# A change to a kernel

A Trainium2 kernel in raw Bass. Each change is traced through the code before it is run; then its result is given, and at the end why.

## The inputs

From the reference program:

~~~python
D_MODEL = 1024
BATCH = 1
SEQ = 256
DEPTH = 2
N_HEADS = 16
HEAD_DIM = D_MODEL // N_HEADS
N_MIXERS = 2
DILATED_GROUPS = ((128, 1), (512, 4), (2048, 16))
N_DIL_GROUPS = len(DILATED_GROUPS)
N_KV_HEADS = 4
Q_PER_KV = N_HEADS // N_KV_HEADS
Q_BLOCK = 128
GRID_W = 64
ROPE_THETA = 10000.0
D_FF = (7 * D_MODEL) // 2
N_EXPERTS = 8
TOP_K = 2
N_MOD = 6
EPS = 1e-6
NEG_INF = -1e30
kernel_name = 'hybrid_dilated_axial_moe_encoder'
_drawn_inputs = setup_inputs
def setup_inputs(seed: int = 0) -> dict:
    key = jax.random.key(seed)
    ks = jax.random.split(key, 18)
    f32 = jnp.float32
    D = D_MODEL
    def nrm(k, shape, fan_in):
        return jax.random.normal(k, shape, f32) * (fan_in ** -0.5)
    return {
        'x': jax.random.normal(ks[0], (BATCH, SEQ, D), f32),
        'c': jax.random.normal(ks[1], (BATCH, D), f32),
        'mod_w': nrm(ks[2], (DEPTH, D, N_MOD * D), D),
        'mod_b': 0.02 * jax.random.normal(ks[3], (DEPTH, N_MOD * D), f32),
        'norm_g': 1.0 + 0.02 * jax.random.normal(ks[4], (DEPTH, 4, D), f32),
        'l0_w_in': nrm(ks[5], (D, N_DIL_GROUPS * 3 * D), D),
        'l0_w_out': nrm(ks[6], (D, D), D),
        'l0_ffn_w_gate': nrm(ks[7], (D, D_FF), D),
        'l0_ffn_w_up': nrm(ks[8], (D, D_FF), D),
        'l0_ffn_w_down': nrm(ks[9], (D_FF, D), D_FF),
        'l1_w_in': nrm(ks[10], (D, D + 2 * N_KV_HEADS * HEAD_DIM), D),
        'l1_q_norm_g': 1.0 + 0.02 * jax.random.normal(ks[11], (HEAD_DIM,), f32),
        'l1_k_norm_g': 1.0 + 0.02 * jax.random.normal(ks[12], (HEAD_DIM,), f32),
        'l1_w_out': nrm(ks[13], (D, D), D),
        'l1_router_w': nrm(ks[14], (D, N_EXPERTS), D),
        'l1_exp_w_gate': nrm(ks[15], (N_EXPERTS, D, D_FF), D),
        'l1_exp_w_up': nrm(ks[16], (N_EXPERTS, D, D_FF), D),
        'l1_exp_w_down': nrm(ks[17], (N_EXPERTS, D_FF, D), D_FF),
    }
def setup_inputs(seed=0):
    import zlib
    import numpy as np
    out = dict(_drawn_inputs(seed))
    spreads = {}
    factors = {'l1_q_norm_g': 3.654, 'l1_k_norm_g': 3.653}
    for name, (base, spread) in spreads.items():
        noise = np.random.default_rng([zlib.crc32(name.encode()), seed]).standard_normal(out[name].shape)
        drawn = base * np.exp(spread * noise) if base else spread * noise
        out[name] = __import__('jax').numpy.asarray(drawn.astype(out[name].dtype))
    for name, factor in factors.items():
        out[name] = (out[name] * factor).astype(out[name].dtype)
    return out
~~~

## The kernel

This version passes the check below. Parts that the changes do not touch are left out, as marked.

~~~python
from contextlib import ExitStack
import numpy as np
import concourse.bass as bass
from concourse import mybir
F32 = mybir.dt.float32
F32R = mybir.dt.float32r
BF16 = mybir.dt.bfloat16
I32 = mybir.dt.int32
ALU = mybir.AluOpType
ACT = mybir.ActivationFunctionType
AX = mybir.AxisListType.X
DGE_RING = 3072
# ... lines 13 to 19 left out
P = 128
D = 1024
T = 256
NT = T // P
KC = D // P
# ... lines 25 to 31 left out
NE = 8
# ... lines 33 to 35 left out
EPS = 1e-6
BIG = 1e30
BANK = 512
RAW = 6
FIRST = 10
SPL = 3
MRAW = 4
TILE = 2048
M_QKV = 0
N_QKV_HALF = NG * 3 * 2
M_WO0 = M_QKV + 2 * N_QKV_HALF
M_FFN = M_WO0 + 4
NHALF = FF // 256
M_IN1 = M_FFN + 3 * NHALF
N_IN1 = 6
V_FFN = 6
M_WO1 = M_IN1 + N_IN1
# ... lines 53 to 106 left out
    for tt in range(NT):
# ... lines 108 to 124 left out
def build(nc, dram, out):
    ctx = ExitStack()
    with ctx:
        def sb(name, shape, dt=F32):
            return ctx.enter_context(nc.sbuf_tensor(name, shape, dt))
        def sem(name):
            return ctx.enter_context(nc.semaphore(name))
# ... lines 132 to 137 left out
        xo = sb("xo", [P, NT, D])
# ... lines 139 to 147 left out
        acol = sb("acol", [P, 4, KC])
        gcol = sb("gcol", [P, 4, KC])
        ss = sb("ss", [P, 8, NT])
        rms = sb("rms", [P, 8, NT])
        rstd = sb("rstd", [P, 8, NT])
# ... lines 153 to 156 left out
        ht = arena[:, 0:KC * T].rearrange("p (k t) -> p k t", k=KC)
# ... lines 158 to 175 left out
        hhi = sb("hhi", [P, BANK], F32R)
        hlo = sb("hlo", [P, BANK], F32R)
# ... lines 178 to 185 left out
        hhb = sb("hhb", [P, 4, P], F32R)
# ... lines 187 to 195 left out
        rt = arena[:, 8960:9600]
        rw = sb("rw", [P, KC, NE])
# ... lines 198 to 203 stand in the diff
        den = sb("den", [P, 32])
        rden = sb("rden", [P, 32])
        R = {name: 16 * n for n, name in enumerate((
            "L", "eq", "cand", "oh1", "l2", "oh2", "mask", "gate", "rank", "tmp", "tmp2", "gt2", "pair"))}
# ... lines 208 to 223 left out
        ps = ctx.enter_context(nc.psum_tensor("ps", [P, 8 * BANK], F32))
        def bank(b, a=0, z=BANK):
            return ps[:, b * BANK + a:b * BANK + z]
# ... lines 227 to 230 left out
        zeroed = sem("zeroed")
# ... lines 232 to 241 left out
        mcol_done = sem("mcol_done")
        turned = sem("turned")
        cols = sem("cols")
        c_act = sem("c_act")
        sq_done = sem("sq_done")
        rs_done = sem("rs_done")
        sqrt_done = sem("sqrt_done")
        hroot = sem("hroot")
        acol_done = sem("acol_done")
        xn_done = sem("xn_done")
        xT_done = sem("xT_done")
        ht_done = sem("ht_done")
        htv_done = sem("htv_done")
# ... lines 255 to 262 left out
        x_new = sem("x_new")
# ... lines 264 to 312 left out
        def shift_of(k):
            return mcol[:, (k // 2) * 6 + (k % 2) * 3, :]
# ... lines 315 to 320 left out
            return vcol[:, at:at + KC]
        first_slots = [raw[SPL + i // 2][:, i % 2 * D:i % 2 * D + D] for i in range(2 * SPL)] + [m[:, :] for m in mraw]
# ... lines 323 to 329 stand in the diff
        @block.sync
        def _(sp):
# ... lines 332 to 340 left out
            def qkv_group(half, g, rr, tiles=range(6)):
                for n in range(3):
                    for c in range(2):
                        if n * 2 + c not in tiles:
                            continue
                        fetch(M_QKV + n * 2 + c, rr, columns(w_in, half * 512 + g * 3 * D + n * D + c * 256),
# ... lines 347 to 440 left out
            for c in range(4):
                sp.wait_ge(x_new, 7 + c // 2)
# ... lines 443 to 447 left out
        def _(pool):
            def fetch_vector(layer, v):
                for kc in range(KC):
                    waits(pool, mod_used, 48 * layer + 8 * v + kc - MRAW + 1)
                    src = dram["mod_w"][layer, kc * P:(kc + 1) * P, bass.ds(v * D, D)]
# ... lines 453 to 463 left out
        def _(act):
            def high(s, rr=0):
                act.wait_ge(landed[s % RAW], 16 * (s // RAW + 1) + 16 * rr)
                waits(act, hi_used, s - SPL + 1 + 6 * rr)
                waits(act, lo_done, s - SPL + 1 + 6 * rr)
                act.activation(whi[s % SPL][:, :], raw[s % RAW][:, :], ACT.Copy).then_inc(hi_done, 1)
            def squares(c, srcs, wait_for=None):
                act.activation(warm[:, :], ones[:, 0:1], ACT.Sqrt)
# ... lines 472 to 492 stand in the diff
                            act.wait_ge(htv_done, 2 * k + q - 1)
                        act.activation(ahi[:, 2 * q:2 * q + 2, :], ht[:, 2 * q:2 * q + 2, :],
                                       ACT.Copy).then_inc(ahi_done, 1)
            def gate_row(k):
                act.wait_ge(gbp_done, k + 1)
                act.activation(gb[:, :], ps[:, 4 * BANK:6 * BANK], ACT.Copy).then_inc(gb_done, 1)
# ... lines 499 to 504 left out
                act.dma_start(gq[:, n, :], dram[name].rearrange("(a d) -> a d", a=1).broadcast_to([P, DH]))\
                   .then_inc(setup, 16)
# ... lines 507 to 512 stand in the diff
            high(0)
            modulated(0)
            for s in range(1, SPL):
                high(s)
# ... lines 517 to 519 left out
            for half in range(2):
                for k in range(N_QKV_HALF):
# ... lines 522 to 524 left out
                    if n == 0:
                        ins = act.activation(QT[:, g, 2 * c:2 * c + 2, :], src, ACT.Copy, scale=float(DH) ** -0.5)
# ... lines 527 to 532 left out
                    high(k + SPL, 3 * half)
# ... lines 534 to 536 left out
                for t in range(12):
                    if t < 8:
                        act.wait_ge(nm_done, 8 * half + t + 1)
                        for r in range(2):
                            ins = act.activation(SB[t % 3][:, r, :], SB[t % 3][:, r, :], ACT.Exp,
                                                 bias=nm[:, 2 * t + r:2 * t + r + 1],
                                                 accum_out=den[:, 2 * t + r:2 * t + r + 1])
                        ins.then_inc(e_done, 1)
                    if 2 <= t <= 9:
                        u = t - 2
                        act.wait_ge(pt_done, 8 * half + u + 1)
                        act.activation(PT[:, u % 2, :, :].rearrange("p r k -> p (r k)"), ps[:, 4 * BANK:6 * BANK],
                                       ACT.Copy).then_inc(pte_a, 1)
                    if t >= 5 and t % 2:
                        jp = (t - 5) // 2
                        act.wait_ge(pv_done, 8 * half + 2 * jp + 2)
                        act.activation(oT[:, bass.ds(half * 4 + jp, 1), :].rearrange("p a t -> p (a t)"),
                                       bank(6 + jp % 2, 0, T), ACT.Copy).then_inc(o_done, 1)
            def mixer_out(at, m, sub, pairs):
                for q in range(2, 4):
                    turned_high(q, pairs - 6 + 2 * q)
                for j in range(3):
# ... lines 559 to 565 stand in the diff
            def before_channel(sub):
                squares(2 + 2 * sub, [xs[:, tt, :] for tt in range(NT)], [(x_new, 2 * sub + tt + 1) for tt in range(NT)])
# ... lines 568 to 573 stand in the diff
                act.activation(sgl, bank(4), ACT.Silu).then_inc(silu_done, 1)
            def hidden_high(f):
# ... lines 576 to 581 left out
            def dense_step(f, s, rr):
                dense_high(f - 1, s + 6 * rr)
                silu(f, s + 1 + 6 * rr)
                high(s + SPL, rr)
                high(s + 1 + SPL, rr)
                high(s + 2 + SPL, rr)
            silu(0, M_FFN + 1)
            high(M_FFN + SPL)
            high(M_FFN + 1 + SPL)
            with act.Fori(0, (NHALF - 2) // 4) as i:
                for k in range(4):
                    dense_step(4 * i + k + 1, M_FFN + 2 + 3 * k, 2 * i)
            dense_step(NHALF - 1, M_FFN + 3 * NHALF - 4, 0)
# ... lines 595 to 603 stand in the diff
                    if k:
                        act.wait_ge(rope, 2 + (k - 1) * ROPE_TILE)
                    act.activation(t2[:, 0].rearrange("p t h d -> p (t h d)"), bank(k % 2), ACT.Square)
                act.activation(qkv[:, :, k * 256:k * 256 + 256], bank(k % 2).rearrange("p (t c) -> p t c", t=NT),
                               ACT.Copy).then_inc(in1_evac, 1)
                high(M_IN1 + k + SPL)
                if k < 5:
                    act.wait_ge(rope, 3 + k * ROPE_TILE)
                    act.activation(hs1[:, 0, k], hs1[:, 1, k], ACT.Sqrt).then_inc(hroot, 1)
            for q in range(6):
                act.wait_ge(pt_done, 16 + q + 1)
                src = bank(4 + q % 2)
                if q < 4:
                    ins = act.activation(QT1[:, 2 * q:2 * q + 2, :], src, ACT.Copy, scale=float(DH) ** -0.5)
# ... lines 618 to 620 left out
            for t in range(20):
                if t < 16:
                    u = t
                    act.wait_ge(nm_done, 16 + u + 1)
                    for r in range(2):
                        ins = act.activation(P1[:, u % 3, r * T:r * T + T], bank(2 * (u % 2) + r, 0, T), ACT.Exp,
                                             bias=nm[:, 2 * u + r:2 * u + r + 1],
# ... lines 628 to 631 left out
                if t >= 5 and t % 2:
                    i = (t - 5) // 2
                    act.wait_ge(pv_done, 16 + 2 * i + 2)
                    act.activation(oT[:, i, :], bank(6 + i % 2, 0, T), ACT.Copy).then_inc(o_done, 1)
# ... lines 636 to 641 stand in the diff
                act.wait_ge(gath, unit)
                waits(act, glo_done, earlier)
                for kc in range(KC):
                    ins = act.activation(dst[:, kc, :], ps[:, b * BANK + kc * n:b * BANK + (kc + 1) * n], ACT.Identity,
                                         bias=shift_of(3)[:, kc:kc + 1], scale=acol[:, 3, kc:kc + 1])
# ... lines 647 to 661 left out
            def step(q, i, before, rr=0, tiles=6, aside=None, early=None, left=None):
                s, kind = tile_of(q, i), PASSES[q]
                high(s + SPL, rr)
                if left is not None:
                    act.wait_ge(w_used, s)
                    act.activation(ye, ps[:, 0:2 * BANK], ACT.Copy).then_inc(ye_done, 1)
# ... lines 668 to 694 left out
            def expert_pass(q, p=0, final=False):
# ... lines 696 to 709 left out
                act.activation(ye, ps[:, 0:2 * BANK], ACT.Copy).then_inc(ye_done, 1)
# ... lines 711 to 723 left out
            act.activation(ye, ps[:, 0:2 * BANK], ACT.Copy).then_inc(ye_done, 1)
# ... lines 725 to 732 left out
        def _(pe):
# ... lines 734 to 758 left out
            def columns_by_tokens(b, s, rr=0, stage=None):
                ready(s, rr)
                for c in range(2):
                    for kc in range(KC):
                        if stage is not None and c == 0 and kc % 2 == 0:
                            pe.wait_ge(alo_done, 4 * stage + kc // 2 + 1)
# ... lines 765 to 784 stand in the diff
                for kc in range(KC):
                    ins = pe.matmul(bank(b, kc, kc + 1), acc[:, kc * P:(kc + 1) * P], ones[:, 0:1], start=True, stop=True)
                ins.then_inc(colsum, 1)
            def spread_gate(sub):
                pe.wait_ge(dg_done, sub + 1)
                for kc in range(KC):
                    ins = pe.matmul(ps[:, 4 * BANK + kc * P:4 * BANK + (kc + 1) * P], ones, dg[:, kc * P:(kc + 1) * P],
                                    start=True, stop=True)
                ins.then_inc(gbp_done, 1)
            def idle_products(b, events, n=4):
                for s, value in events:
                    pe.wait_ge(s, value)
                    for _ in range(n):
                        pe.matmul(bank(b), zb[:, :], zb[:, :].unsqueeze(1).broadcast_to([P, BANK // P, P]),
                                  start=True, stop=True, skip_group_check=True)
            def through_boundary(sub):
# ... lines 801 to 814 stand in the diff
            def out_part(k, m, sub, j, tt):
                if tt == 0:
                    pe.wait_ge(alo_done, 4 * k + j + 1)
                    ready(m + j)
                    if j == 3:
                        spread_gate(sub)
                for n in range(2):
                    for kk in range(2):
                        kc = 2 * j + kk
                        ins = products(bank(2 * tt + n), act_T(kc, tt * P, tt * P + P),
                                       weights(m + j, kk * D + n * BANK, kk * D + n * BANK + BANK),
# ... lines 826 to 830 left out
            def mixer_out(k, m, sub, done):
                for part in range(done, 4 * NT):
                    out_part(k, m, sub, part // NT, part % NT)
# ... lines 834 to 854 left out
            for half in range(2):
# ... lines 856 to 880 left out
                for t in range(11):
# ... lines 882 to 898 left out
                    if t >= 3:
# ... lines 900 to 903 left out
                        if u == 2:
                            pe.wait_ge(mcol_done, 2 * half + 4)
                        for c, (kt, g) in enumerate(((0, 0), (1, 0), (tt, 1), (tt, 2))):
                            for r in range(2):
                                j = 2 * jp + r
                                ins = pe.matmul(ps[64 * r:64 * r + DH, (6 + jp % 2) * BANK + tt * P:
                                                   (6 + jp % 2) * BANK + tt * P + P],
                                                V0[:, kt, g, j * DH:j * DH + DH], PT[:, u % 2, r, c * P:c * P + P],
                                                start=(c == 0), stop=(c == 3))
                        ins.then_inc(pv_done, 1)
                    if t == 8:
# ... lines 915 to 921 stand in the diff
            def hidden_T(f):
                pe.wait_ge(h_ready, f + 1)
# ... lines 924 to 926 left out
            def down_tile(f, s, rr, last=False):
                pe.wait_ge(hlo_done, f + 1)
                ready(s, rr)
                for tt in range(NT):
                    for n in range(2):
                        for k in range(2):
                            fc = 2 * k + tt
                            ins = products(bank(2 * tt + n), (hhi[:, fc * P:fc * P + P], hlo[:, fc * P:fc * P + P]),
                                           weights(s, k * D + n * BANK, k * D + n * BANK + BANK), False, last and k == 1,
# ... lines 936 to 939 left out
            def dense_step(f, s, rr, V=None):
# ... lines 941 to 943 left out
                columns_by_tokens(5, s + 1, rr)
                down_tile(f - 1, s + 2, rr)
# ... lines 946 to 953 stand in the diff
                for k in range(4):
                    dense_step(4 * i + k + 1, M_FFN + 2 + 3 * k, 2 * i, V_FFN + 2 * i + k // 2 if k % 2 else None)
            dense_step(NHALF - 1, M_FFN + 3 * NHALF - 4, 0)
            pe.wait_ge(h_ready, NHALF)
# ... lines 958 to 965 stand in the diff
                tokens_by_columns(k % 2, M_IN1 + k, 0, 3 if k == 0 else None)
            idle_products(6, [(rope, ROPE_END - n) for n in (9, 7, 5, 3, 1)], 3)
# ... lines 968 to 977 left out
            def scores(u):
# ... lines 979 to 983 left out
                for r in range(2):
                    ins = pe.matmul(bank(2 * (u % 2) + r, 0, T), QT1[64 * r:64 * r + 64, i, tt * P:tt * P + P],
# ... lines 986 to 988 left out
            for t in range(19):
# ... lines 990 to 999 left out
                if t >= 16:
                    out_part(4, M_WO1, 2, (t - 16) // NT, (t - 16) % NT)
                if t < 15:
                    scores(t + 1)
                if t >= 3:
# ... lines 1005 to 1008 left out
                    for r in range(2):
                        for tk in range(NT):
                            at = D + NKV * DH + i // 2 * DH
                            ins = pe.matmul(ps[64 * r:64 * r + DH, (6 + i % 2) * BANK + tt * P:
                                               (6 + i % 2) * BANK + tt * P + P],
# ... lines 1014 to 1016 left out
            mixer_out(4, M_WO1, 2, 3)
            through_boundary(2)
# ... lines 1019 to 1030 stand in the diff
            pe.wait_ge(route, R_CHOSEN)
            mask = [rt[:, R["mask"] + tt * NE:R["mask"] + tt * NE + NE] for tt in range(NT)]
            for at, first, second in ((0, ones, ones), (NE, upper, None), (2 * NE, ones, upper)):
                pe.matmul(bank(5, at, at + NE), first, mask[0], start=True, stop=second is None)
                if second is not None:
                    ins = pe.matmul(bank(5, at, at + NE), second, mask[1], start=False, stop=True)
            ins.then_inc(counted, 1)
            def gather_block(sel, n, b):
                for kc in range(KC):
                    for tt in range(NT):
                        ins = pe.matmul(ps[:, b * BANK + kc * n:b * BANK + (kc + 1) * n], xo[:, tt, kc * P:(kc + 1) * P],
# ... lines 1042 to 1063 left out
            def expert_tiles(q, ba, bb, s, rr, between=None):
                for k in range(2):
                    if k and between:
                        between()
                    high, low = [], []
# ... lines 1069 to 1086 left out
            def downs(q, i, s, rr, after=None):
# ... lines 1088 to 1092 left out
                if wide:
                    pe.wait_ge(gb_copied, steps_b(*after) + 1)
                    pe.wait_ge(ub_copied, steps_b(*after) + 1)
                for k in range(2):
                    high, low = [], []
# ... lines 1098 to 1209 left out
        def _(dve):
            def low(s, rr=0):
                dve.wait_ge(hi_done, s + 1 + 6 * rr)
                waits(dve, w_used, s - SPL + 1 + 6 * rr)
                dve.tensor_tensor(wlo[s % SPL][:, :], raw[s % RAW][:, :], whi[s % SPL][:, :].bitcast(F32),
                                  ALU.subtract).then_inc(lo_done, 1)
            def mod_tile(V, kc):
# ... lines 1217 to 1224 left out
                if kc == 0:
                    waits(dve, colsum, V)
                    dve.tensor_scalar(acc[:, :], src, c, None, ALU.mult).then_inc(mod_used, 1)
                else:
                    dve.wait_ge(mod_used, 8 * V + kc)
                    dve.scalar_tensor_tensor(acc[:, :], src, c, acc[:, :], ALU.mult, ALU.add).then_inc(mod_used, 1)
            def mod_store(V, b=7):
# ... lines 1232 to 1250 stand in the diff
                dve.wait_ge(acol_done, k + 1)
                for q in (2, 3):
                    dve.wait_ge(xT_done, 4 * k + q + 1)
                    for j in range(2):
                        kc = 2 * q + j
                        ins = dve.tensor_scalar(ht[:, kc, :], bank(turned_bank(k, q), j * T, j * T + T),
                                                acol[:, k, kc:kc + 1], shift_of(k)[:, kc:kc + 1], ALU.mult, ALU.add)
                    ins.then_inc(htv_done, 1)
            def low_stationary(k):
                for q in range(4):
                    dve.wait_ge(ahi_done, 4 * k + q + 1)
                    dve.tensor_tensor(alo[:, 2 * q:2 * q + 2, :], ht[:, 2 * q:2 * q + 2, :],
                                      ahi[:, 2 * q:2 * q + 2, :].bitcast(F32), ALU.subtract).then_inc(alo_done, 1)
            def diagonals(sub):
                dve.wait_ge(mcol_done, sub // 2 * 6 + sub % 2 * 3 + 3)
                dve.tensor_tensor(gcol[:, sub, :], gate_of(sub), norm_of(sub, 1), ALU.mult).then_inc(gcol_done, 1)
                dve.wait_ge(gcol_done, sub + 1)
                for kc in range(KC):
# ... lines 1269 to 1283 stand in the diff
                mod_tile(0, kc)
            dve.wait_ge(turned, 1)
            dve.tensor_copy(vcol[:, 0:64], bank(4, 0, 64))
            dve.tensor_copy(bcol[:, :], bank(4, 128, 224)).then_inc(cols, 1)
            dve.wait_ge(cols, 1)
            mod_store(0)
            for kc in range(KC):
# ... lines 1291 to 1293 left out
                if kc == 3:
                    low(0)
            mod_store(1)
            modulation(0)
            modulated(0)
            low_stationary(0)
            for s in range(1, SPL):
                low(s)
# ... lines 1302 to 1305 left out
            for half in range(2):
# ... lines 1307 to 1315 left out
                dve.tensor_scalar(cst[:, C_DIST:NCONST], cst[:, C_DIST:NCONST], 1.0 / 16, None,
                                  ALU.mult).then_inc(dist_ok, 1)
# ... lines 1318 to 1321 left out
                for t in range(9):
                    if t < 8:
# ... lines 1324 to 1328 left out
                        for r in range(2):
                            dve.scalar_tensor_tensor(SB[u % 3][:, r, :], cst[:, at:at + SEEN], -slope(2 * jp + r),
                                                     bank(2 * (u % 2) + r), ALU.mult, ALU.add).then_inc(sb_done, 1)
# ... lines 1332 to 1335 left out
                    if t >= 1:
                        u = t - 1
                        dve.wait_ge(e_done, 8 * half + u + 1)
                        dve.reciprocal(rden[:, 2 * u:2 * u + 2], den[:, 2 * u:2 * u + 2]).then_inc(rd_done, 1)
                        dve.wait_ge(rd_done, 8 * half + u + 1)
                        for r in range(2):
                            ins = dve.tensor_scalar(SB[u % 3][:, r, :], SB[u % 3][:, r, :],
                                                    rden[:, 2 * u + r:2 * u + r + 1], None, ALU.mult)
                        ins.then_inc(pn_done, 1)
            def mixer_out(k, m, c, sub):
                for q in range(2, 4):
                    turned_low(k, q)
                diagonals(sub)
# ... lines 1349 to 1361 stand in the diff
                dve.wait_ge(w_used, used)
                dve.tensor_tensor(hsb, sgl, bank(5), ALU.mult).then_inc(h_ready, 1)
# ... lines 1364 to 1366 left out
            def dense_step(f, s, rr, V=None, between=()):
                low(s + SPL, rr)
# ... lines 1369 to 1373 left out
                low(s + 1 + SPL, rr)
                for k in between[2:4]:
                    mod_tile(V, k)
                low(s + 2 + SPL, rr)
                for k in between[4:]:
                    mod_tile(V, k)
            low(M_FFN + SPL)
            hidden(0, M_FFN + 2)
            low(M_FFN + 1 + SPL)
            with dve.Fori(0, (NHALF - 2) // 4) as i:
                for k in range(4):
                    V = V_FFN + 2 * i + k // 2
                    dense_step(4 * i + k + 1, M_FFN + 2 + 3 * k, 2 * i, V, range(6, KC) if k % 2 else range(6))
                    if k % 2:
# ... lines 1388 to 1400 stand in the diff
                ins.then_inc(rope, 1)
                dve.wait_ge(rope, step[0])
            for tt in range(NT):
                for n in range(2):
# ... lines 1405 to 1407 left out
                    dve.tensor_tensor(cg[:, tt, n, :], gq[:, n, :], cst[:, C_COS + tt * DH:C_COS + tt * DH + DH], ALU.mult)
                    for c in range(2):
                        ins = dve.tensor_tensor(so[:, :, c, :], g[:, :, 1 - c, :], sn[:, :, c, :], ALU.mult)
            chain(ins)
            for k in range(N_IN1):
                if k < 5:
# ... lines 1414 to 1416 left out
                    chain(dve.tensor_reduce(hs1[:, 2, k], t2[:, 0], AX, ALU.add))
                    chain(dve.tensor_scalar(hs1[:, 1, k], hs1[:, 2, k], 1.0 / DH, EPS, ALU.mult, ALU.add))
                low(M_IN1 + k + SPL)
                if k < 5:
                    dve.wait_ge(hroot, k + 1)
                    chain(dve.reciprocal(hs1[:, 2, k], hs1[:, 0, k]))
# ... lines 1423 to 1434 left out
                    else:
                        dst = t1[:, :, D:D + 2 * NKV * DH].rearrange("p t (h c d) -> p t h c d", h=NKV, c=2)
                        for c in range(2):
                            ins = dve.tensor_tensor(dst[:, :, :, c, :], qk, t2[:, 1], ALU.add)
                        chain(ins)
            assert step[0] == ROPE_END, step
            for t in range(19):
                if t < 16:
                    u = t
                    dve.wait_ge(s_done, 16 + u + 1)
                    src = ps[:, 2 * (u % 2) * BANK:2 * (u % 2) * BANK + 2 * BANK].rearrange("p (r c) -> p r c", r=2)
                    dve.tensor_reduce(nm[:, 2 * u:2 * u + 2], src[:, :, 0:T], AX, ALU.max, negate=True).then_inc(nm_done, 1)
                if 1 <= t <= 16:
                    u = t - 1
                    dve.wait_ge(e_done, 16 + u + 1)
                    dve.reciprocal(rden[:, 2 * u:2 * u + 2], den[:, 2 * u:2 * u + 2]).then_inc(rd_done, 1)
                    dve.wait_ge(rd_done, 16 + u + 1)
                    for r in range(2):
                        pr = P1[:, u % 3, r * T:r * T + T]
                        ins = dve.tensor_scalar(pr, pr, rden[:, 2 * u + r:2 * u + r + 1], None, ALU.mult)
                    ins.then_inc(pn_done, 1)
                if 2 <= t <= 17:
                    u = t - 2
                    dve.wait_ge(pt_done, 22 + u + 1)
# ... lines 1459 to 1469 stand in the diff
                    ins = dve.tensor_scalar(Selb[:, tt, :], iota[:, 0:HP], v[tt], None, ALU.is_equal)
                ins.then_inc(sel_done, 1)
            made = [0]
            def routing(ins):
                made[0] += 1
                ins.then_inc(route, 1)
                dve.wait_ge(route, made[0])
            def r3(name):
                return rt[:, R[name]:R[name] + 16].rearrange("p (t e) -> p t e", t=NT)
            def per_tile(at):
                return rt[:, at:at + 2]
            def spread(v):
                return v.unsqueeze(2).broadcast_to([P, NT, NE])
            def over_tiles(v):
# ... lines 1484 to 1490 stand in the diff
                routing(dve.tensor_tensor(r3("cand"), r3("eq"), over_tiles(desc), ALU.mult))
                routing(dve.tensor_reduce(per_tile(fx), r3("cand"), AX, ALU.max))
                routing(dve.tensor_tensor(r3(oh), over_tiles(desc), spread(per_tile(fx)), ALU.is_equal))
                if oh == "oh1":
                    routing(dve.scalar_tensor_tensor(rt[:, R["l2"]:R["l2"] + 16], rt[:, R["oh1"]:R["oh1"] + 16], -BIG,
                                                     rt[:, R["L"]:R["L"] + 16], ALU.mult, ALU.add))
            routing(dve.tensor_tensor(r3("mask"), r3("oh1"), r3("oh2"), ALU.add))
# ... lines 1498 to 1500 left out
            dve.wait_ge(counted, 1)
            routing(dve.scalar_tensor_tensor(rt[:, R["rank"]:R["rank"] + 16], bank(5, NE, 3 * NE), 1.0,
# ... lines 1503 to 1508 stand in the diff
            def by_place(v):
                return v.unsqueeze(1).broadcast_to([P, NE, NE])
            def square(v):
                return v.rearrange("p (a e) -> p a e", a=NE)
            def tiled(v, n=NE):
                return v.rearrange("p (t q) -> p t q", t=NT)
            def routing_gates():
                dve.wait_ge(e_gate, 1)
                routing(dve.tensor_scalar(per_tile(R_G2), per_tile(R_E), 1.0, None, ALU.add))
                routing(dve.reciprocal(per_tile(R_G1), per_tile(R_G2)))
                routing(dve.tensor_tensor(per_tile(R_G2), per_tile(R_E), per_tile(R_G1), ALU.mult))
                routing(dve.tensor_tensor(r3("gate"), r3("oh1"), spread(per_tile(R_G1)), ALU.mult))
                routing(dve.tensor_tensor(r3("gt2"), r3("oh2"), spread(per_tile(R_G2)), ALU.mult))
                routing(dve.tensor_tensor(r3("gate"), r3("gate"), r3("gt2"), ALU.add))
            def routing_order():
                routing(dve.scalar_tensor_tensor(key, bank(5, 0, NE), float(NE), desc, ALU.mult, ALU.add))
                routing(dve.memset(key[:, 0:1], -1.0))
                routing(dve.tensor_tensor(square(above), by_place(key),
                                          key.unsqueeze(2).broadcast_to([P, NE, NE]), ALU.is_gt))
                routing(dve.tensor_reduce(place, square(above), AX, ALU.add))
# ... lines 1529 to 1532 left out
                dve.tensor_copy(ids[0:1, 0:NE], idf[0:1, 0:NE]).then_inc(routed, 1)
# ... lines 1534 to 1558 left out
            def routing_extra():
# ... lines 1560 to 1570 left out
                dve.tensor_copy(ids[0:1, NE:LOOPS + 1], idf[0:1, NE:LOOPS + 1]).then_inc(routed, 1)
# ... lines 1572 to 1584 left out
            def add_scattered(q, tt, b, p=0):
                u = q - 2 + p
                dve.wait_ge(y_add, 1 + 4 * u + 2 * tt)
                for n in range(2):
                    dve.wait_ge(scat, 4 * u + 2 * tt + n + 1)
                    part_y = yacc[:, tt, n * BANK:n * BANK + BANK]
                    dve.tensor_tensor(part_y, part_y, bank(b + n), ALU.add).then_inc(y_add, 1)
# ... lines 1592 to 1652 left out
            def step(q, i, before, p=0, tiles=6, aside=None, post=None):
                s, kind, rr = tile_of(q, i), PASSES[q], NF * p
                if before is not None and has_b(PASSES[before[0]]):
# ... lines 1656 to 1658 left out
                    dve.tensor_tensor(sb_h.rearrange("p f t -> p (f t)"), sb_s, bank(7, 4 * HP, 8 * HP),
                                      ALU.mult).then_inc(hb_done, 1)
# ... lines 1661 to 1748 left out
~~~

## The check

Each version is built for the chip and then run in the instruction-level simulator with its race detector on. The run must end, and the outputs must be finite and agree with the reference within bounds. A version can fail by a data race, a semaphore race, a deadlock, NaN or inf, wrong values, a read of memory that it has not written, or a refusal by the build. The simulator fills memory that was never written with NaN and refuses most reads of bytes that still belong to an earlier tile.

## Change 1, to the kernel above

~~~diff
--- before.py
+++ after.py
@@ -198,6 +198,7 @@
         tab = sb("tab", [P, NEXTRA + 3, 4])
         cur = sb("cur", [P, 8])
         warm = sb("warm", [P, 1])
+        eps = sb("eps", [P, 1])
         idf = sb("idf", [P, 16])
         ids = sb("ids", [1, 16], I32)
         nm = sb("nm", [P, 32])
@@ -323,7 +324,7 @@
         def first_at(m):
             return m if m < FIRST else m - FIRST
         def turned_bank(k, q):
-            return q if k == 0 and q >= 2 else 4 + q % 2
+            return q if k == 0 and q >= 2 else 4 + q
         def waits(eng, s, value):
             if not isinstance(value, int) or value > 0:
                 eng.wait_ge(s, value)
@@ -472,21 +473,22 @@
                 for tt in range(NT):
                     if wait_for:
                         act.wait_ge(*wait_for[tt])
-                    act.activation(xo[:, tt, :], srcs[tt], ACT.Square,
+                    act.activation(xo[:, tt, :], srcs[tt], ACT.Square, scale=float(D) ** -0.5,
                                    accum_out=ss[:, c, tt:tt + 1]).then_inc(sq_done, 1)
-                act.wait_ge(rs_done, 2 * c + 1)
-                act.activation(rstd[:, c, :], rms[:, c, :], ACT.Sqrt).then_inc(sqrt_done, 1)
+                    act.wait_ge(sq_done, 2 * c + tt + 1)
+                    act.activation(rms[:, c, tt:tt + 1], ss[:, c, tt:tt + 1], ACT.Sqrt,
+                                   bias=eps[:, 0:1]).then_inc(sqrt_done, 1)
             def modulated(k, split=True):
                 act.wait_ge(acol_done, k + 1)
-                for q in range(2):
-                    act.wait_ge(xT_done, 4 * k + q + 1)
-                    for j in range(2):
-                        kc = 2 * q + j
-                        ins = act.activation(ht[:, kc, :], bank(turned_bank(k, q), j * T, j * T + T), ACT.Identity,
-                                             bias=shift_of(k)[:, kc:kc + 1], scale=acol[:, k, kc:kc + 1])
-                    ins.then_inc(ht_done, 1)
-                if split:
-                    for q in range(4):
+                for q in range(4):
+                    if q < 2:
+                        act.wait_ge(xT_done, 4 * k + q + 1)
+                        for j in range(2):
+                            kc = 2 * q + j
+                            ins = act.activation(ht[:, kc, :], bank(turned_bank(k, q), j * T, j * T + T), ACT.Identity,
+                                                 bias=shift_of(k)[:, kc:kc + 1], scale=acol[:, k, kc:kc + 1])
+                        ins.then_inc(ht_done, 1)
+                    if split:
                         if q < 2:
                             act.wait_ge(ht_done, 2 * k + q + 1)
                         else:
@@ -507,6 +509,7 @@
             act.dma_start(rw[:, :, :], dram["l1_router_w"].rearrange("(k p) e -> p k e", p=P)).then_inc(setup, 16)
             act.wait_ge(c_landed, 16)
             act.activation(ccol[:, :], vcol[:, 64:72], ACT.Silu).then_inc(c_act, 1)
+            act.wait_ge(zeroed, 1)
             act.wait_ge(setup, SETUP)
             act.wait_ge(x_landed, TOKENS)
             squares(0, [xs[:, tt, :] for tt in range(NT)])
@@ -559,7 +562,6 @@
                     high(m + j + SPL)
                 gate_row(sub)
                 squares_out(1 + 4 * (sub // 2), sub, m + 4)
-                high(m + 3 + SPL)
             def squares_out(c, sub, used):
                 squares(c, [ps[:, 2 * tt * BANK:2 * (tt + 1) * BANK] for tt in range(NT)],
                         [(first_out, sub + 1), (w_used, used)])
@@ -568,6 +570,7 @@
             mixer_out(1, M_WO0, 0, 8)
             before_channel(0)
             modulated(1)
+            high(M_WO0 + 3 + SPL)
             def silu(f, used):
                 act.wait_ge(w_used, used)
                 waits(act, h_ready, f)
@@ -595,9 +598,9 @@
             dense_high(NHALF - 1, M_IN1 - 1)
             gate_row(1)
             squares_out(3, 1, M_IN1)
-            high(M_IN1 - 1 + SPL)
             before_channel(1)
             modulated(2)
+            high(M_IN1 - 1 + SPL)
             for k in range(N_IN1):
                 act.wait_ge(w_used, M_IN1 + k + 1)
                 if k < 5:
@@ -636,6 +639,7 @@
             mixer_out(4, M_WO1, 2, 16)
             before_channel(2)
             modulated(3, split=False)
+            high(M_WO1 + 3 + SPL)
             act.wait_ge(route, R_DIFF)
             act.activation(rt[:, R_E:R_E + 2], rt[:, R_D:R_D + 2], ACT.Exp).then_inc(e_gate, 1)
             def evacuate_gather(dst, hi, n, b, unit, earlier):
@@ -765,20 +769,16 @@
                         ins = products(bank(b, c * T, c * T + T), weights(s, kc * 256 + c * P, kc * 256 + c * P + P),
                                        act_T(kc, 0, T), kc == 0, kc == KC - 1, c == 1 and kc == KC - 1, True)
                 ins.then_inc(w_used, 1)
-            def transpose_stream(k, src_ready, after=None):
-                src_ready()
-                for q in range(4):
-                    if q >= 2:
-                        if k:
-                            pe.wait_ge(ht_done, 2 * k + q - 1)
-                        if after:
-                            after(q - 2)
-                    for j in range(2):
-                        for tt in range(NT):
+            def transpose_stream(k, src_ready):
+                for tt in range(NT):
+                    src_ready(tt)
+                    for q in range(4):
+                        for j in range(2):
                             kc = 2 * q + j
                             ins = pe.transpose(bank(turned_bank(k, q), (2 * j + tt) * P, (2 * j + tt + 1) * P),
                                                xo[:, tt, kc * P:(kc + 1) * P], ident)
-                    ins.then_inc(xT_done, 1)
+                        if tt == NT - 1:
+                            ins.then_inc(xT_done, 1)
             def column_sums(V, b=7):
                 pe.wait_ge(mod_used, 8 * V + 8)
                 waits(pe, mcol_done, V)
@@ -801,14 +801,14 @@
                 c = 2 * sub + 1
                 idle_products(6, ((sq_done, 2 * c + 1), (sq_done, 2 * c + 2), (rs_done, 2 * c + 2),
                                   (post_t, 2 * sub + 1), (post_t, 2 * sub + 2), (x_new, 2 * sub + 1),
-                                  (x_new, 2 * sub + 2), (sq_done, 2 * c + 4), (rs_done, 2 * c + 4)))
+                                  (x_new, 2 * sub + 2), (sq_done, 2 * c + 3)))
             pe.wait_ge(zeroed, 1)
             pe.wait_ge(vectors, VECTORS)
             pe.transpose(bank(4, 0, 64), rows[0:64, 0, :], ident[0:64, 0:64])
             pe.transpose(bank(4, 128, 224), rows[0:96, 1, :], ident[0:96, 0:96]).then_inc(turned, 1)
             idle_products(6, [(mod_used, n) for n in range(4, KC)], 3)
             column_sums(0)
-            transpose_stream(0, lambda: (pe.wait_ge(xn_done, 2), pe.wait_ge(cols, 1)))
+            transpose_stream(0, lambda tt: (pe.wait_ge(xn_done, tt + 1), pe.wait_ge(cols, 1)))
             idle_products(6, [(mod_used, n) for n in range(KC + 3, 2 * KC)], 5)
             column_sums(1)
             idle_products(6, ((colsum, 2), (mcol_done, 2), (acol_done, 1), (ht_done, 1)), 5)
@@ -915,7 +915,7 @@
                         ahead[half][0]()
             mixer_out(1, M_WO0, 0, 3)
             through_boundary(0)
-            transpose_stream(1, lambda: pe.wait_ge(xn_done, 4))
+            transpose_stream(1, lambda tt: pe.wait_ge(xn_done, 3 + tt))
             def open_banks(n):
                 for b in range(n):
                     pe.matmul(bank(b), zb[:, :], zb[:, :].unsqueeze(1).broadcast_to([P, BANK // P, P]), start=True, stop=False, skip_group_check=True)
@@ -946,8 +946,6 @@
                 if V is not None:
                     column_sums(V)
             open_banks(4)
-            idle_products(6, ((htv_done, 3),))
-            pe.wait_ge(htv_done, 4)
             columns_by_tokens(4, M_FFN, 0, 2)
             columns_by_tokens(5, M_FFN + 1)
             with pe.Fori(0, (NHALF - 2) // 4) as i:
@@ -958,8 +956,8 @@
             spread_gate(1)
             down_tile(NHALF - 1, M_IN1 - 1, 0, last=True)
             through_boundary(1)
-            transpose_stream(2, lambda: pe.wait_ge(xn_done, 6))
-            idle_products(6, ((htv_done, 5), (htv_done, 6)))
+            pe.wait_ge(mcol_done, 12)
+            transpose_stream(2, lambda tt: pe.wait_ge(xn_done, 5 + tt))
             for k in range(N_IN1):
                 if k >= 2:
                     pe.wait_ge(in1_evac, k - 1)
@@ -1019,12 +1017,16 @@
             def logits_part(q):
                 for kc in (2 * q, 2 * q + 1):
                     for tt in range(NT):
-                        ins = pe.matmul(bank(6 + tt, 0, NE), ht[:, kc, tt * P:tt * P + P], rw[:, kc, :],
+                        ins = pe.matmul(bank(2 + tt, 0, NE), ht[:, kc, tt * P:tt * P + P], rw[:, kc, :],
                                         start=(kc == 0), stop=(kc == KC - 1))
                 return ins
-            transpose_stream(3, lambda: pe.wait_ge(xn_done, 8), logits_part)
+            transpose_stream(3, lambda tt: pe.wait_ge(xn_done, 7 + tt))
+            pe.wait_ge(ht_done, 7)
+            logits_part(0)
             pe.wait_ge(htv_done, 7)
             logits_part(2)
+            pe.wait_ge(ht_done, 8)
+            logits_part(1)
             pe.wait_ge(htv_done, 8)
             logits_part(3).then_inc(logits, 1)
             idle_products(1, [(route, n) for n in (1, 3, 5, 7, 9, 11)], 3)
@@ -1232,19 +1234,17 @@
                 dve.wait_ge(colsum, V + 1)
                 dve.tensor_tensor(mcol[:, bass.ds(V, 1), :].rearrange("p a k -> p (a k)"), bank(b, 0, KC),
                                   bcol[:, bass.ds(V * KC, KC)], ALU.add).then_inc(mcol_done, 1)
-            def root(c):
-                dve.wait_ge(sq_done, 2 * (c + 1))
-                dve.tensor_scalar(rms[:, c, :], ss[:, c, :], 1.0 / D, EPS, ALU.mult, ALU.add).then_inc(rs_done, 1)
-                dve.wait_ge(sqrt_done, c + 1)
-                dve.reciprocal(rstd[:, c, :], rstd[:, c, :]).then_inc(rs_done, 1)
-                dve.wait_ge(rs_done, 2 * c + 2)
+            def root(c, tt):
+                dve.wait_ge(sqrt_done, 2 * c + tt + 1)
+                dve.reciprocal(rstd[:, c, tt:tt + 1], rms[:, c, tt:tt + 1]).then_inc(rs_done, 1)
+                dve.wait_ge(rs_done, 2 * c + tt + 1)
             def modulation(k):
                 dve.wait_ge(mcol_done, k // 2 * 6 + k % 2 * 3 + 2)
                 dve.scalar_tensor_tensor(acol[:, k, :], scale_of(k), 1.0, norm_of(k, 0), ALU.add,
                                          ALU.mult).then_inc(acol_done, 1)
             def normalise(c, n):
-                root(c)
                 for tt in range(NT):
+                    root(c, tt)
                     dve.tensor_scalar(xo[:, tt, :], xs[:, tt, :], rstd[:, c, tt:tt + 1], None,
                                       ALU.mult).then_inc(xn_done, 1)
             def modulated(k):
@@ -1269,15 +1269,15 @@
                     ins = dve.tensor_scalar(dg[:, kc * P:(kc + 1) * P], ident, gcol[:, sub, kc:kc + 1], None, ALU.mult)
                 ins.then_inc(dg_done, 1)
             def residual(c, sub, ys):
-                root(c)
                 dve.wait_ge(gb_done, sub + 1)
                 for tt in range(NT):
+                    root(c, tt)
                     dve.scalar_tensor_tensor(xo[:, tt, :], ys[tt], rstd[:, c, tt:tt + 1], gb[:, :], ALU.mult,
                                              ALU.mult).then_inc(post_t, 1)
-                for tt in range(NT):
                     dve.wait_ge(post_t, 2 * sub + tt + 1)
                     dve.tensor_tensor(xs[:, tt, :], xs[:, tt, :], xo[:, tt, :], ALU.add).then_inc(x_new, 1)
             y_banks = [ps[:, 2 * tt * BANK:2 * (tt + 1) * BANK] for tt in range(NT)]
+            dve.memset(eps[:, :], EPS)
             dve.memset(zb[:, :], 0.0).then_inc(zeroed, 1)
             dve.wait_ge(c_act, 1)
             for kc in range(KC):
@@ -1349,13 +1349,12 @@
                 for j in range(3):
                     low(m + j + SPL)
                 residual(c, sub, y_banks)
+            modulation(1)
             mixer_out(1, M_WO0, 1, 0)
-            modulation(1)
-            dve.wait_ge(x_new, 2)
             normalise(2, 1)
-            low(M_WO0 + 3 + SPL)
             modulated(1)
             low_stationary(2)
+            low(M_WO0 + 3 + SPL)
             diagonals(1)
             def hidden(f, used):
                 dve.wait_ge(silu_done, f + 1)
@@ -1388,13 +1387,12 @@
                         mod_store(V)
             dense_step(NHALF - 1, M_FFN + 3 * NHALF - 4, 0)
             hidden_low(NHALF - 1, hsb)
+            modulation(2)
             residual(3, 1, y_banks)
-            modulation(2)
-            dve.wait_ge(x_new, 4)
             normalise(4, 2)
-            low(M_IN1 - 1 + SPL)
             modulated(2)
             low_stationary(3)
+            low(M_IN1 - 1 + SPL)
             step = [0]
             def chain(ins):
                 step[0] += 1
@@ -1459,11 +1457,9 @@
                     dve.tensor_copy(PT1[:, u % 2, :], bank(4 + u % 2)).then_inc(pte_v, 1)
                 if t in (15, 16):
                     turned_low(4, t - 15)
+            modulation(3)
             mixer_out(4, M_WO1, 5, 2)
-            modulation(3)
-            dve.wait_ge(x_new, 6)
             normalise(6, 3)
-            low(M_WO1 + 3 + SPL)
             modulated(3)
             def slots(v):
                 for tt in range(NT):
@@ -1484,7 +1480,7 @@
                 return v.unsqueeze(1).broadcast_to([P, NT, NE])
             desc = cst[:, C_DESC:C_DESC + NE]
             dve.wait_ge(logits, 1)
-            routing(dve.tensor_copy(r3("L"), ps[:, 6 * BANK:8 * BANK].rearrange("p (t c) -> p t c", t=NT)[:, :, 0:NE]))
+            routing(dve.tensor_copy(r3("L"), ps[:, 2 * BANK:4 * BANK].rearrange("p (t c) -> p t c", t=NT)[:, :, 0:NE]))
             for src, mx, fx, oh in (("L", R_M1, R_F, "oh1"), ("l2", R_M2, R_F2, "oh2")):
                 routing(dve.tensor_reduce(per_tile(mx), r3(src), AX, ALU.max))
                 routing(dve.tensor_tensor(r3("eq"), r3(src), spread(per_tile(mx)), ALU.is_equal))
@@ -1503,6 +1499,7 @@
                                              rt[:, R["mask"]:R["mask"] + 16], ALU.add, ALU.mult))
             routing(dve.tensor_scalar(rt[:, R["rank"]:R["rank"] + 16], rt[:, R["rank"]:R["rank"] + 16], -1.0, None, ALU.add))
             slots([rt[:, R["rank"] + tt * NE:R["rank"] + tt * NE + 1] for tt in range(NT)])
+            low(M_WO1 + 3 + SPL)
             dve.tensor_tensor(fold, ident[:, 0:HP], ident[:, HP:P], ALU.add).then_inc(fold_done, 1)
             experts = cst[:, C_EI:C_EI + NE]
             order = cst[:, C_ORDER:C_ORDER + NE]
~~~

### Trace

1. Hunks in order.
- New SBUF `eps` [P,1].
- `turned_bank`: k=0 gives banks 4,5,2,3 as before; k>=1 gives 4,5,6,7 in place of 4,5,4,5.
- `squares`: Square scaled by D^-0.5; per tile a wait on `sq_done`, then Sqrt from `ss` to `rms` with bias `eps`; `sqrt_done` now counts two per c; the `rs_done` wait goes.
- `modulated` on ScalarE interleaves `ht` and `ahi` by q.
- ScalarE waits for `zeroed` before `squares(0)`.
- `high(m+3+SPL)` leaves `mixer_out` and the dense tail, and returns after `modulated(1)`, `(2)` and `(3)`.
- `transpose_stream`: tt outermost, no `ht_done` waits, `xT_done` on the last tt.
- `through_boundary` event list; PE waits around stages 1 and 2 removed; `mcol_done` 12 added.
- Logits move to banks 2,3, in order 0,2,1,3.
- VectorE: `root(c, tt)`, `normalise`, `residual`, `eps` memset, `modulation` earlier, `low` later, logits read from banks 2:4.

2. Who writes `eps` before ScalarE reads it? `dve.memset(eps[:, :], EPS)` precedes `dve.memset(zb[:, :], 0.0).then_inc(zeroed, 1)`, and ScalarE has `act.wait_ge(zeroed, 1)`. The increment sits on the second memset. The Trainium skill's VectorE page says the next op starts only once the pipe empties, yet that this is no visibility fence for a following reader on the engine without a semaphore. Here the reader is another engine and waits on the later memset's completion, and VectorE is described as strict FIFO. The same shape carries `vcol`, copied before the `cols` increment. The order holds. A per-partition [P,1] bias is legal for an ACTIVATE.

3. Values. (x/32)^2 summed is the mean, since 1024^-0.5 = 1/32 exactly. Sqrt(mean + EPS) goes into `rms`, and the reciprocal into `rstd`. The old form was sqrt(sum/1024 + EPS). Same number up to rounding.

4. Counts. c=0: `sq_done` 1,2; `sqrt_done` 1,2; `rs_done` 1,2. c=1: 3,4 in each. The waits `2 * c + tt + 1` match, and c runs 0..6 in order in the printed calls. Each semaphore has one incrementing engine. `through_boundary(0)`: c=1, waits `sq_done` 3,4, `rs_done` 4, `post_t` 1,2, `x_new` 1,2, `sq_done` 5. The last comes from `squares(2)` tile 0, which needs only `x_new` 1. For sub=2, c=5 the list ends at `sq_done` 13. No cycle. Callers of `root` or users of `sqrt_done` in left-out lines cannot be checked.

5. `xo` is both the dump of Square and the normalised data. Can VectorE write `xo[:,0]` while ScalarE still dumps there? `root(c,0)` waits for `sqrt_done` 2c+1, issued after ScalarE's own wait on `sq_done` 2c+1; ScalarE is then in `xo[:,1]`, other bytes. In the next stage, `squares(2)` tile 0 waits for `x_new` 1, whose add has read `xo[:,0]`. VectorE meanwhile works on tile 1. Disjoint.

6. PSUM in `residual`: VectorE now reads banks 0,1 while ScalarE squares banks 2,3 or PE finishes tt=1 there. ScalarE's read of 0,1 ended by `sq_done`, and it had waited for `first_out`. Different banks, so no conflict. `gb_done` is waited for first; `gate_row` comes ahead of `squares_out` on ScalarE, so that wait is met.

7. Stage 1 transposes into banks 4..7. Banks 4,5 held the gate row: `xn_done` 3 follows `gb_done` 1, so they are free. Bank 6: idle products are PE's own, and matmuls complete in order. Is bank 7 still being read by `mod_store`? In half 1, u=2, `pe.wait_ge(mcol_done, 2 * half + 4)` gives 6, covering V=0..5. PV results in 6,7 reach `oT`, whose low parts PE awaited through `alo_done` in `out_part`.

8. Stage 2: V=6..11 are summed in the Fori (3 trips, two V each). `pe.wait_ge(mcol_done, 12)` covers `mod_store(11)`, which VectorE issues inside the loop, ahead of the final dense step. Satisfiable, and bank 7 is free.
Stage 3: no new column sums. PV banks 6,7 with i=6,7 are evacuated before `alo_done` 20, which PE waited for at j=3.

9. Transposes with tt outermost put tt=0 in all four banks, then tt=1 in other columns. A later start flag clears bits, not data. `xT_done` for q is on its tt=1, j=1 transpose; PE completes in order, so it covers both tiles. The readers of bank(q) begin while PE is in bank(q+1). `xn_done` values are 1+tt, 3+tt, 5+tt, 7+tt against n = 0..3: match.

10. Removed waits `htv_done` 3,4 ahead of `columns_by_tokens(4, M_FFN, 0, 2)`. It writes bank 4 after `alo_done` 9. That needs `ahi_done` 9, which follows `ht_done` 3, ScalarE's last read of bank 4. Bank 5 may still be under read by ScalarE then, since `ahi` q=0 no longer waits for `ht` q=1; it is written only by `columns_by_tokens(5, ...)`, after `alo_done` 12. Banks 6,7 were read by VectorE's `modulated(1)` before `low_stationary(2)`. Closed.

11. Does the same weakening hurt other stages? Stage 2's first product goes to bank 0, and `idle_products(6, rope)` comes after all stage-3 `alo_done` waits. Stage 0's first product bank is in left-out lines; only bank 5 there would be exposed, and nothing printed shows it. `open_banks(4)` follows `xn_done` 4, after every read of y banks 0..3.

12. Logits in banks 2,3: their last readers are squares(5) and residual(5), both before `xn_done` 7. Parts wait for `ht_done` 7, `htv_done` 7, `ht_done` 8, `htv_done` 8; stage 3 raises `ht_done` 7,8 and `htv_done` 7,8. kc order 0,1,4,5,2,3,6,7 starts at kc 0 and stops at kc 7. VectorE copies `2 * BANK:4 * BANK`, the same banks. The count in bank 5 comes after `ht_done` 8.

13. `modulation(k)` earlier: needs `mcol_done` 5, 8, 11 for k=1,2,3; available are 6, 12, 12. It writes its own `acol` row.

14. Moved `high`/`low`. Tile M_WO0+6 = M_FFN+2 is first used in `down_tile`; the tiles of the first two products are M_FFN and M_FFN+1, split within `mixer_out`. ScalarE needs `lo_done` M_FFN, given by `low(M_WO0+SPL)` and `+1`. The dense tail is alike: M_IN1+2 is moved, while M_IN1 and M_IN1+1 are ready. For M_WO1+6, the `low` stands after `slots` and after `counted`, which needs only `route`; PE's first expert tile M_WO1+4 is already split. ScalarE's `high` needs no routing. No loop, and tile order on both engines is unchanged.

15. Weighing. No fault in the printed lines. The riskiest new access is bank 4 in the first FFN product without the old `htv_done` waits, closed by `alo_done` 9 behind `ht_done` 3. What remains is unseen code: the final residual and the first QKV bank. The forecast is a pass.

Verdict before the run: it passes the check (chance of passing: 85 in 100).

### Result

The version passed the check. It also gave the right result on a Trainium2 chip.

## Why change 1 passed

A near version deadlocked:

~~~text
DeadlockException: Deadlock detected!
simulate(): machine quiescent with 15 timeline(s) still parked — deadlock:
  The program has branches, so an instruction said to be still to come may never run.
  Core 0: PE is stuck at I-14880 (Matmult, kernel.py:1062): lo_done (Sem112) is 427 and must be >= 428. Everything found on this core that adds to it has run; DVE I-18028 (TensorTensor, kernel.py:1216) is the last in program order.
[cut]
~~~

From that version to this one:

~~~diff
--- before.py
+++ after.py
@@ -1500,4 +1500,5 @@
             routing(dve.tensor_scalar(rt[:, R["rank"]:R["rank"] + 16], rt[:, R["rank"]:R["rank"] + 16], -1.0, None, ALU.add))
             slots([rt[:, R["rank"] + tt * NE:R["rank"] + tt * NE + 1] for tt in range(NT)])
+            low(M_WO1 + 3 + SPL)
             dve.tensor_tensor(fold, ident[:, 0:HP], ident[:, HP:P], ALU.add).then_inc(fold_done, 1)
             experts = cst[:, C_EI:C_EI + NE]
~~~

The move of the weight split for tile M_WO1+6 is where this could most easily have broken. The old call, `low(M_WO1 + 3 + SPL)` before `modulated(3)`, is gone; it returns after `slots(...)`, in code shared with routing. ScalarE keeps its half, `high(M_WO1 + 3 + SPL)`.

Rule, from the code and the message: `lo_done` is one running count over tiles. Each `low(s)` adds one, and the waits are absolute (`s - SPL + 1`), so each removed `low` must return exactly once, in tile order.

The near version differs only in lacking that call. The message fits: PE holds at "lo_done (Sem112) is 427 and must be >= 428", and everything found that adds to it has run. The count is one short. Likely each earlier PE wait was met by the next tile's increment, so only the last had none; PE's wait lines are not printed. The products of tile M_WO1+6 would also use a stale low part.

The new place cannot block itself. VectorE waits there for `hi_done` and `w_used` M_WO1+4. The first comes from ScalarE's `high`, placed before its `route` wait; the second comes from the last output tile, M_WO1+3, which precedes the logits on PE.

The trace in hindsight. The forecast was right. Step 14 decided it: it paired the moved `high` and `low` and found tile order unchanged, though it never stated that a lost `low` leaves the count one short. Two of its details are false. "is first used in `down_tile`": M_FFN+2 is the first tile of `dense_step(1, M_FFN+2)`, whose `silu` waits for `w_used` M_FFN+3, while its `down_tile` takes M_FFN+4. "given by `low(M_WO0+SPL)` and `+1`": `low(M_WO0+SPL)` alone brings `lo_done` to M_WO0+4 = M_FFN. Neither changes the finding. The doubts in steps 4 and 11 rested on left-out lines (other users of `root`, first QKV bank); the simulator and chip runs showed no failure from them.

To carry over. When a change moves a tile's split past other code on two engines, check that each removed `high` and `low` returns exactly once, in tile order, ahead of the next tile's. With absolute waits on a running count, one lost increment may stop the kernel only at the last wait.
